# Transformer block with two gated FFNs and an attention-and-pooling mixer

A Trainium2 kernel in Tile, and a series of changes to it. Each change is traced through the code, then its result is given.

The kernel runs a gated FFN, a mixer that joins attention with windowed pooling, a second gated FFN and a final norm over 512 tokens of width 1024. Weights arrive in chunks through `fetch`, are split into `hi` and `lo` float32r parts, and `mm3` makes a product from three matmuls on those parts. TensorE accumulates into eight PSUM banks, handed out by `nb` or named directly, while VectorE, ScalarE and GpSimd do the norms, rope, softmax, pooling and gating between matmul steps, in part through hooks keyed by `k`. SBUF is reused by giving new tiles the tags of finished ones in pools with `bufs=1`, so each new tile waits until the last access of the old one. Within one tile the recorded reads and writes order the engines, and the queues follow the order in which the code is written under `tc.manual_schedule()`.

## The inputs

The reference program's inputs, by name, type and shape:

~~~text
x: float32 [1, 512, 1024]
c: float32 [1, 1024]
positions: int32 [1, 512]
w_ada: float32 [1, 1024, 9216]
b_ada: float32 [1, 9216]
g_norm_ffn1: float32 [1, 1024]
w_ffn1_in: float32 [1, 1024, 5632]
w_ffn1_out: float32 [1, 2816, 1024]
g_norm_mix: float32 [1, 1024]
w_in: float32 [1, 1024, 4608]
w_pool: float32 [1, 4, 64, 64]
pool_scale: float32 [1, 256]
w_pool_branch: float32 [1, 256, 1024]
w_attn_branch: float32 [1, 256, 1024]
w_out: float32 [1, 1024, 1024]
g_norm_ffn2: float32 [1, 1024]
w_ffn2_in: float32 [1, 1024, 5632]
w_ffn2_out: float32 [1, 2816, 1024]
g_final: float32 [1024]
~~~

## The kernel

This version passes the check below. Parts that the changes do not touch are left out, as marked.

~~~python
from contextlib import ExitStack
import numpy as np
import concourse.bass as bass
import concourse.tile as tile
from concourse import mybir
F32 = mybir.dt.float32
F32R = mybir.dt.float32r
I32 = mybir.dt.int32
AF = mybir.ActivationFunctionType
OP = mybir.AluOpType
P = 128
T = 512
HT = 256
D = 1024
KT = 8
DFF = 2816
FT = DFF // P
EPS = 1e-6
NEG = -1.0e30
CW = 1024
POOL_W = (2, 4, 8, 16)
ROPE_THETA = 10000.0
HEAD_DIM = 64
TWO_PI = 2.0 * np.pi
# ... lines 25 to 34 left out
def _fmajor(w, cols):
    k = w.shape[0] // P
    return w[:, cols].reshape(k, P, len(cols)).transpose(1, 0, 2).reshape(P, -1)
def _tiles(*starts):
    return [np.arange(s, s + P) for s in starts]
def _blocks(w, c0, c1, j):
    rows = (w[:D // 2], w[D // 2:])
    return [np.concatenate([_fmajor(rows[i], x) for x in _tiles(c + j * P, c + j * P + P)], axis=1)
            for i, c in ((0, c0), (0, c1), (1, c1), (1, c0))]
# ... lines 44 to 59 left out
POOLED = np.concatenate([np.arange(64) + 64 * g for g in (0, 2, 1, 3)])
# ... lines 61 to 63 left out
    def qk(g):
        for base in (256, 1024):
            for hp in (0, 1):
                ch.append(_fmajor(w_in, base + (4 * g + 2 * hp) * 64 + np.arange(P)))
# ... lines 68 to 88 left out
FIRST = 4
RING = 7 * 1024 + 128
SHIFT = 16
PLAIN = {0: 6, 2: 4}
PARTS = ((0, 4), (4, 8), (8, 12), (12, 16), (16, 22))
NH = 6
MERGED = (6, 7, 0, 1, 2, 3, 4, 5)
GATES = (2560, 3584)
def pairs_before(n, part):
    k1 = PARTS[part][1]
    return k1 if part + 1 == len(PARTS) or (n == 2 and part == 0) else k1 + 2
def chunk_widths():
    outs = [D] * (KT // 2 * (len(PARTS) - 1)) + [(FT - PARTS[-1][0]) * P] * KT
    f1 = [2 * FIRST * P] * KT + [D] * (2 * (FT - FIRST)), outs
    mix = [D] * 24 + [4 * P] * 2 + ([D] * 4 + [4 * P] * 2) * (KT // 2 - 1) + [D] * KT
    return f1, mix, ([D] * (2 * FT), outs)
class Kernel:
    def __init__(self, ctx, tc, a, out):
        self.ctx, self.tc, self.nc, self.a, self.out = ctx, tc, tc.nc, a, out
        self.build()
# ... lines 109 to 138 left out
        def shift(i):
            self.shifted.update(range(len(self.order) - i, len(self.order)))
# ... lines 141 to 176 left out
    def fetch(self, n=None):
        n = len(self.order) - 1 if n is None else min(n, len(self.order) - 1)
        while self.fetched <= self.order[n][1]:
            i = self.fetched
            name, off, w = self.loads[i]
            free = self.small if self.small is not None and w <= T else self.free
            if not free:
                break
            src = self.a[name][off:off + P * w].rearrange("(p n) -> p n", p=P)
            self.buf[i] = free.pop(0)
            for c in self.pieces(i, w):
                self.nc.sync.dma_start(self.buf[i][:, c], src[:, c])
            self.fetched += 1
    def pieces(self, i, w):
        return [slice(0, w)] if i else [slice(0, w // 2), slice(w // 2, w)]
    def source(self, x):
        return self.buf[x[1]] if x[0] == "raw" else self.X[x[1]]
# ... lines 194 to 200 left out
    def unit(self, i):
        return self.units.get(i, P)
# ... lines 203 to 217 left out
    def split(self, n):
        self.split_lo()
        while self.done <= min(n, len(self.order) - 1) and self.split_hi():
            self.split_lo()
# ... lines 222 to 263 left out
    def look(self, ahead=3):
        if self.held is not None:
            return
        self.fetch()
        self.split(self.pos + ahead)
    def take(self):
        i = self.pos
        self.split(i)
        assert self.done > i
        self.pos += 1
        u, res = self.unit(i), []
        for o, c in self.at[i]:
            for x in range(o, o + c.stop - c.start, u):
                res.append((self.hi[:, x:x + u], self.lo[:, x:x + u]))
        return res
    def mm3(self, ps, hi, lo, uh, ul, start, stop):
        M = self.nc.tensor.matmul
        M(ps, hi, uh, start=start, stop=False)
        M(ps, hi, ul, start=False, stop=False)
        M(ps, lo, uh, start=False, stop=stop)
    def settle(self, bank, hi, uh):
        self.nc.tensor.matmul(bank[:, :HT - SHIFT], hi, uh[:, SHIFT:HT], start=True, stop=True, skip_group_check=True)
    def nb(self):
        b = self.banks[self.bi % len(self.banks)]
        self.bi += 1
        return b
    def ada_fetch(self, j, n=1):
        t = self.ada_free.pop(0) if self.ada_free is not None else self.adaw.tile([P, D], F32, name="ada")
# ... lines 292 to 308 left out
    def ada_fin(self, which, j0, j1, g=None):
# ... lines 310 to 314 left out
        elif which == "half":
            nc.vector.tensor_scalar(m, m, 0.5, None, op0=OP.mult)
    def bg(self):
        if self.ada_next >= self.ada_stop:
            return
        self.bg_fetch()
        self.ada_do(self.ada_next)
        self.ada_next += 1
        self.bg_fetch()
        s, k = divmod(self.ada_next, 8)
        if k == 0:
            s -= 1
            kind = ("shift", "scale", None)[s % 3]
            if s % 3 == 2:
                kind = "gate" if s == 5 else "half"
            self.ada_fin(kind, 8 * s, 8 * s + 8, self.g(s // 3))
    def bg_fetch(self):
        while self.ada_ahead < min(self.ada_stop, self.ada_next + self.ada_depth) and self.ada_free != []:
            self.ada_fetch(self.ada_ahead)
            self.ada_ahead += 1
    def g(self, n):
        return self.vecs[:, 72 + 8 * n:80 + 8 * n]
    def sumsq(self, m, src):
        nc = self.nc
        if m == 0:
            nc.scalar.activation(self.acc, src, AF.Square)
            return lambda: None
        s = self.tp.tile([P, T], F32, name="ut")
        nc.scalar.activation(s, src, AF.Square)
        return lambda: nc.vector.tensor_tensor(self.acc, self.acc, s, op=OP.add)
    def stats_t(self, bank, hs, parts=None, between=None):
# ... lines 346 to 355 left out
        self.nc.vector.reciprocal(r, r)
    def spread(self, bank, hs):
        for t in range(hs.start, hs.stop, P):
            self.nc.tensor.matmul(bank[:, t:t + P], self.r4[:, t // P:t // P + 1].to_broadcast([P, P]), self.ident,
                                  start=True, stop=True)
        self.Rn[hs.start] = bank
    def norm_t(self, n, k, hs):
        G = self.mod[:, 24 * n + 8 + k:24 * n + 9 + k]
        t = self.tp.tile([P, T], F32, name="ut")
# ... lines 365 to 367 left out
    def norm_x(self, k, hs, t):
        u = self.Xall.rearrange("p (a h k t) -> p a h k t", a=2, h=2, k=4)[:, k // 4, :, k % 4, :]
        self.nc.scalar.activation(u, t.rearrange("p (h t) -> p h t", h=2), AF.Identity, bias=self.mod[:, k:k + 1], scale=1.0)
    def norm_u(self, n, k, hs, t, rest=True):
        S = self.mod[:, 24 * n + k:24 * n + k + 1]
# ... lines 373 to 379 left out
    def norm_a(self, n, k, hs):
        t = self.norm_t(n, k, hs)
        self.norm_u(n, k, hs, t)
        return t
    def norm_b(self, n, k, hs, t):
        S = self.mod[:, 24 * n + k:24 * n + k + 1]
        self.nc.vector.scalar_tensor_tensor(self.UL[k][:, hs], t[:, hs], S, self.UH[k][:, hs],
                                            op0=OP.add, op1=OP.subtract)
# ... lines 388 to 399 left out
    def tail_step(self, m, hs, bank, gate, s):
        Hm = self.H[m][:, hs]
        self.nc.vector.scalar_tensor_tensor(Hm, bank[:, hs], gate[:, m:m + 1], Hm, op0=OP.mult, op1=OP.add)
        self.nc.scalar.activation(s, Hm, AF.Square)
    def out_tail(self, ms, ksrc, gate, nxt, squares):
        nc = self.nc
        tiles, starts, put = {}, {}, []
# ... lines 407 to 444 left out
    def out_end(self, ms, ksrc, gate):
# ... lines 446 to 451 left out
        def scaled(m, hs):
            nc.scalar.activation(self.O[m][:, hs], self.H[m][:, hs], AF.Copy, scale=self.g(3)[:, m:m + 1])
        def final(e, m, hs, r):
            o = self.O[m][:, hs]
            e.tensor_tensor(o, o, r[:, hs], op=OP.mult)
        def store(m0, m1, hs, queue):
            queue.dma_start(self.out[m0 * P:m1 * P, hs].rearrange("(m p) t -> p m t", p=P), self.OO[:, m0:m1, hs])
        for h, hs in enumerate((A, Bh)):
            for m in ms:
# ... lines 461 to 480 left out
                s = self.tp.tile([P, T], F32, name="ut")[:, :HT]
# ... lines 482 to 496 left out
        def warm(n):
            for _ in range(n):
                nc.tensor.matmul(free[:, :P], self.ones, self.ones, start=True, stop=True)
# ... lines 500 to 537 left out
    def ffn_post(self, j, s, pb):
        nc = self.nc
        h = self.fw.tile([P, T], F32, name=("hf", "u3")[j % 2])
# ... lines 541 to 544 left out
    def ffn_silu(self, j, pa):
        s = self.fw.tile([P, T], F32, name=("sl", "u2")[j % 2])
        self.nc.scalar.activation(s, pa, AF.Silu)
        return s
    def ffn_tile(self):
# ... lines 550 to 554 left out
        return b
    def ffn_pair(self, j, beside=lambda: None):
        pa = self.ffn_tile()
        beside()
# ... lines 559 to 562 left out
    def u_steps(self, n):
        nc, v = self.nc, self.nc.vector
        (a11, a12), (a21, a22) = self.U4
        def add(o, x, y, op):
            return lambda: v.tensor_tensor(o, x, y, op=op)
        def split(i, u):
# ... lines 569 to 571 left out
            return parts if n else lambda: [f() for f in parts]
        def whole(u, k):
            x = slice(k, k + 4)
            hi, lo = (y.rearrange("p (k t) -> p k t", k=KT)[:, x, :HT] for y in (self.UHv, self.ULv))
            return lambda: v.tensor_tensor(u.rearrange("p (k t) -> p k t", k=4), hi, lo, op=OP.add)
# ... lines 577 to 585 left out
    def later(self, n, f):
        self.put.append((self.now + n, f))
    def product(self, bank, u, start, extra=0):
        M = self.nc.tensor.matmul
# ... lines 590 to 599 left out
    def duo(self, j, first, last, extra):
# ... lines 601 to 605 left out
        S = []
# ... lines 607 to 610 left out
        A, B, C = self.nb(), self.nb(), self.nb()
        s = self.fw.tile([P, 2 * T], F32, name="sl")
        c = self.fw.tile([P, 2 * T], F32, name="hf")
        u2, u3, p5 = (self.fw.tile([P, T], F32, name=x) for x in ("u2", "u3", "p5"))
# ... lines 615 to 617 left out
        def mult():
            v.tensor_tensor(c, s, c, op=OP.mult)
        def high():
            copy(self.HHall[:, j % NH * T:(j % NH + 2) * T], c)
        def low():
            x = slice(j % NH * T, (j % NH + 2) * T)
            v.tensor_tensor(self.HLall[:, x], c, self.HHall[:, x], op=OP.subtract)
# ... lines 625 to 672 left out
    def more(self):
        self.ready = True
        self.free += self.rawx[1:]
    def open_ffn(self):
        st = ExitStack()
        fp, self.fw, xp = (st.enter_context(self.tc.tile_pool(name=x, bufs=1)) for x in ("f", "fw", "fx"))
        self.HHall, self.HLall = (fp.tile([P, NH * T], F32R, name=x) for x in ("HI", "HK"))
        self.HH, self.HL = ([x[:, i * T:(i + 1) * T] for i in range(NH)] for x in (self.HHall, self.HLall))
        self.Xall = xp.tile([P, 4 * D], F32, name="X")
# ... lines 682 to 684 left out
    def open_sums(self):
        st = ExitStack()
        bp = st.enter_context(self.tc.tile_pool(name="fs", bufs=1))
        self.S = []
        for i in range(3):
            self.S.append([bp.tile([P, 4 * HT], F32R, name=f"S{x}{i}") for x in "HL"])
        self.S.append([x.rearrange("p (k t) -> p k t", k=KT)[:, :4, HT:] for x in (self.UHv, self.ULv)])
        return st
    def ffn(self, n, j, last=None):
        nc, v = self.nc, self.nc.vector
        gate = self.mod[:, 24 * n + 16:24 * n + 24]
        def beside():
            if n == 0:
                self.bg()
                if part == 0:
                    self.bg()
        for part, (k0, k1) in enumerate(PARTS):
# ... lines 702 to 735 left out
            def ks(m):
                w = self.take()
                self.split_hi()
                return [(hi, lo, *hk[k]) for k, (hi, lo) in enumerate(w)]
            self.look()
            if n == 2:
                self.sums.close()
                op = self.f2.enter_context(self.tc.tile_pool(name="f2o", bufs=1))
                self.OO = op.tile([P, KT * T], F32, name="out").rearrange("p (m t) -> p m t", m=KT)
# ... lines 745 to 769 left out
    def beside_out(self, part):
        if part == 0:
            assert not self.adat
            self.ada_pool.close()
            self.ada_free, self.ada_stop = [self.cs, self.AR], 48
            self.bg_fetch()
            self.sums = self.open_sums()
            self.todo, last = self.splits[:3], self.splits[3]
            self.ready = False
            self.todo.append(self.more)
            return last
        if part == len(PARTS) - 1:
            assert self.ada_next == 48 and not self.adat, self.ada_next
            self.ada_free = None
            self.retired = self.rawx
            self.free = [b for b in self.free if not any(b is x for x in self.rawx)]
# ... lines 786 to 789 left out
    def mix_sums(self, x, slots):
        nc, v = self.nc, self.nc.vector
        b, H, L = self.cs, {}, {}
        def whole(o, k, h):
            hi, lo = (y.rearrange("p (k t) -> p k t", k=KT)[:, k:k + 4, h * HT:(h + 1) * HT] for y in (self.UHv, self.ULv))
            v.tensor_tensor(o.rearrange("p (k t) -> p k t", k=4), hi, lo, op=OP.add)
        def hi(i):
            H[i] = slots[i][0]()
            nc.scalar.activation(H[i], x[i], AF.Copy)
        def lo(i):
            L[i] = slots[i][1]()
            v.tensor_tensor(L[i], x[i], H[i], op=OP.subtract)
        sub = lambda o, y, z: v.tensor_tensor(o, y, z, op=OP.subtract)
        def last():
            u = x[3].rearrange("p (k t) -> p k t", k=4)
            nc.scalar.activation(self.S[3][0], u, AF.Copy)
            sub(self.S[3][1], u, self.S[3][0])
            self.S[:3] = [[H[i], L[i]] for i in range(3)]
        self.S = [None] * 3 + [[y.rearrange("p (k t) -> p k t", k=KT)[:, :4, HT:] for y in (self.UHv, self.ULv)]]
        return [lambda: whole(b, 0, 1), lambda: whole(x[0], 4, 1), lambda: v.tensor_tensor(x[0], x[0], b, op=OP.add),
                lambda: whole(x[1], 0, 0), lambda: sub(x[2], x[1], b), lambda: sub(x[1], x[0], x[1]),
                lambda: (hi(0), whole(x[3], 4, 0)), lambda: lo(0), lambda: sub(x[3], x[3], x[1]), lambda: hi(1),
                lambda: hi(2), lambda: lo(2), lambda: lo(1)], last
    def trig(self):
        nc, v = self.nc, self.nc.vector
        pos = self.a["pos"]
        ang, n, r, cs = (self.tr[:, i * P:i * P + w] for i, w in ((0, P), (1, P), (2, P), (3, 2 * P)))
        for q in range(4):
            nc.sync.dma_start(self.pi[32 * q:32 * q + 32], bass.AP(tensor=pos.tensor, offset=pos.offset + q * P,
                                                                   ap=[[0, 32], [1, P]]))
        magic = 1.5 * 2.0 ** 23
        lim = float(np.nextafter(np.float32(np.pi), np.float32(0)))
        todo = [lambda: v.tensor_copy(ang, self.pi),
                lambda: v.tensor_scalar(ang, ang, self.invf, None, op0=OP.mult),
                lambda: v.tensor_scalar(n, ang, 1.0 / TWO_PI, None, op0=OP.mult),
                lambda: v.tensor_scalar(n, n, magic, None, op0=OP.add),
                lambda: v.tensor_scalar(n, n, -magic, None, op0=OP.add)]
        src = ang
        for c in _cw_parts():
            todo.append(lambda c=c, src=src: v.scalar_tensor_tensor(r, n, -c, src, op0=OP.mult, op1=OP.add))
            src = r
        todo.append(lambda: v.tensor_scalar(r, r, lim, -lim, op0=OP.min, op1=OP.max))
        def sines():
            nc.scalar.activation(cs[:, :P], r, AF.Abs)
            nc.scalar.activation(cs[:, :P], cs[:, :P], AF.Sin, bias=self.hpi, scale=-1.0)
            nc.scalar.activation(cs[:, P:], r, AF.Sin)
        def store():
            for q in range(4):
                nc.sync.dma_start(self.scr2.rearrange("f (s q t) -> f s q t", s=2, q=4)[:, :, q, :],
                                  cs[32 * q:32 * q + 32].rearrange("f (s t) -> f s t", s=2))
        return todo + [sines, lambda: None, store]
    def trig_spread(self):
        for b in range(4):
            self.nc.sync.dma_start(self.cs[32 * b:32 * b + 32], self.scr2)
    def scratch(self, i):
        return self.rt.tile([P, 528], F32, name=f"rt{i}") if i else self.tr[:, :528]
# ... lines 846 to 854 left out
    def rope_b(self, dst, hp, classes, w):
        v = self.nc.vector
        d = dst[:, hp * T:hp * T + T].rearrange("p (c i) -> p c i", c=classes)
        v.tensor_tensor(w, w, self.sin, op=OP.mult)
        v.tensor_tensor(d, d, w.rearrange("p (i c) -> p c i", c=classes), op=OP.add)
    def mm_tile(self, hooks=()):
        hooks = dict(hooks)
        self.look()
        w = self.take()
        b = self.nb()
        for k in range(KT):
            for f in hooks.get(k, ()):
                f()
            self.mm3(b, *w[k], self.UH[k], self.UL[k], k == 0, k == KT - 1)
        return b
    def at_tokens(self, u):
        kind, n, hp = u
        return (1, 2) if kind else (0,), slice(n * P, n * P + P)
    def at_scores(self, u):
# ... lines 874 to 876 left out
        for i, g in enumerate(gs):
            for h in range(2):
# ... lines 879 to 884 left out
                S = self.bS[h][:, 2 * P * hp:2 * P * hp + 2 * P]
                nc.tensor.matmul(S[:, o], q[:, toks], k[:, ks], start=True, stop=True, skip_group_check=True)
    def at_exp(self, u):
        kind, n, hp = u
        nc = self.nc
        p = self.aw.tile([P, T], F32, name="prob")
        nb = self.aw.tile([P, 2], F32, name="negmax")
# ... lines 892 to 897 left out
        for h in range(2):
            cs = slice(h * 256 + c0, h * 256 + 256)
            S = self.bS[h][:, 2 * P * hp + c0:2 * P * hp + 2 * P]
# ... lines 901 to 908 left out
    def at_turn(self, u):
# ... lines 910 to 917 left out
        pt = self.aw.tile([P, T], F32, name="probT")
# ... lines 919 to 924 left out
    def at_values(self, u):
# ... lines 926 to 935 left out
        if hp == 1:
            o = self.o23.rearrange("p a (i c) -> p a c i", c=4)[:, :, n] if kind else self.o1[:, :, n * P:n * P + P]
            self.nc.vector.tensor_copy(o, self.bO[:, :256].rearrange("p (a i) -> p a i", a=2))
    def at_swap(self):
        nc = self.nc
        nc.sync.dma_start(self.scr.rearrange("(i c) f -> i c f", c=4), self.st)
        nc.sync.dma_start(self.stn, self.scr.rearrange("(n i) f -> i n f", n=4))
    def at_merge(self):
        nc, v = self.nc, self.nc.vector
        st = lambda name: self.stp.tile([P, 16], F32, name=name)
# ... lines 946 to 948 left out
        v.tensor_tensor(r4(M), r4(self.m1), m23, op=OP.max)
        v.tensor_tensor(e1, self.m1, M, op=OP.subtract)
        v.tensor_tensor(r4(e2), m23, r4(M), op=OP.subtract)
        nc.scalar.activation(e1, e1, AF.Exp, scale=0.125)
        nc.scalar.activation(e2, e2, AF.Exp, scale=0.125)
# ... lines 954 to 958 left out
        v.tensor_tensor(self.f[:, :, 4:], r4(e2), r4(d1), op=OP.mult)
    def at_fT(self, bank):
        nc, v = self.nc, self.nc.vector
        for n in range(4):
            nc.tensor.matmul(bank[:8, n * P:n * P + P], self.f[:, n, :], self.ident, start=True, stop=True,
                             skip_group_check=True)
        nc.scalar.activation(self.fT[:8], bank[:8], AF.Copy)
        v.tensor_tensor(self.fT[32:40], bank[:8], self.fT[:8], op=OP.subtract)
    def at_spread(self, banks):
        for i, b in enumerate(banks):
            hp, w = i // 2, i % 2
            self.nc.tensor.matmul(b, self.sel[:, (4 * w + 2 * hp) * 64:(4 * w + 2 * hp + 2) * 64], self.fT, start=True,
                                  stop=True)
    def at_y(self, banks):
        nc, v = self.nc, self.nc.vector
        for hp in range(2):
            x, y = self.o1[:, hp, :], self.o23[:, hp, :]
            v.tensor_tensor(x, x, banks[2 * hp], op=OP.mult)
            v.tensor_tensor(y, y, banks[2 * hp + 1], op=OP.mult)
            v.tensor_tensor(x, x, y, op=OP.add)
            nc.scalar.activation(self.YH[hp], x, AF.Copy)
            v.tensor_tensor(self.YL[hp], x, self.YH[hp], op=OP.subtract)
    def pool_diff(self, t, bank):
        nc, g = self.nc, self.nc.gpsimd
        w0 = POOL_W[2 * t]
        p, a, b = (self.scratch(i) for i in range(3))
        if t:
            p = self.v23.rearrange("p c f -> p (c f)")[:, 2 * T:2 * T + 528]
        d = self.kt[0][:, T * t:T * t + T]
        g.memset(p[:, :16], 0.0)
        nc.scalar.activation(p[:, 16:], bank, AF.Copy)
        src, w, bufs = p, 1, [a, b]
        have = {}
        while w < 2 * w0:
            rows = slice(0, P) if 2 * w <= w0 else slice(64, P)
            o = bufs[0] if src is not bufs[0] else bufs[1]
            g.tensor_tensor(o[rows, 2 * w - 1:], src[rows, 2 * w - 1:], src[rows, w - 1:528 - w], op=OP.add)
            src, w = o, 2 * w
            have[w] = o
        for half, w in ((0, w0), (1, 2 * w0)):
            rows = slice(64 * half, 64 * half + 64)
            s = have[w]
            ic = self.icnt[rows, 16 * t:16 * t + 16]
            g.tensor_scalar(d[rows, 16:], s[rows, 32:], 1.0 / w, None, op0=OP.mult)
            g.tensor_tensor(d[rows, :16], s[rows, 16:32], ic, op=OP.mult)
            g.tensor_tensor(d[rows], d[rows], p[rows, 16:], op=OP.subtract)
        self.pd[t] = d
    def pool_map(self, high, low):
        nc = self.nc
        self.PH, self.PL = high, low
        banks = (self.bO, self.bS[0])
        for t in range(2):
            for r in range(2):
                rows = slice(64 * r, 64 * r + 64)
                nc.tensor.matmul(banks[r][64 * t:64 * t + 64], self.wpool[rows, t * P + 64 * r:t * P + 64 * r + 64],
                                 self.pd[t][rows], start=True, stop=True, skip_group_check=True)
        for r, b in enumerate(banks):
            sc = self.vecs[:, 104 + r:105 + r]
            nc.scalar.activation(self.PH[r], b, AF.Copy, scale=sc)
            nc.vector.scalar_tensor_tensor(self.PL[r], b, sc, self.PH[r], op0=OP.mult, op1=OP.subtract)
    def mix(self):
        nc, tc = self.nc, self.tc
        v, M = nc.vector, nc.tensor.matmul
        self.prob, self.probT, self.pd = {}, {}, {}
        self.ready = False
        self.ti = 0
        outer = ExitStack()
        mp = outer.enter_context(tc.tile_pool(name="mx", bufs=1))
        x = [mp.tile([P, D], F32, name=n) for n in ("PH", "YL", "YH")]
        two = lambda n: [t[:, i * T:(i + 1) * T] for t in [mp.tile([P, D], F32R, name=n)] for i in range(2)]
        wide = lambda pool, n: lambda: pool.tile([P, D], F32R, name=n)
        ma = outer.enter_context(tc.tile_pool(name="ma", bufs=1))
        with tc.tile_pool(name="rt", bufs=1) as self.rt, tc.tile_pool(name="aw", bufs=2) as self.aw, \
                tc.tile_pool(name="stp", bufs=1) as self.stp:
            self.qt = [ma.tile([P, 2 * T], F32, name=f"q{g}") for g in range(3)]
            self.kt = [ma.tile([P, 2 * T], F32, name=f"k{g}") for g in range(3)]
            self.v1 = ma.tile([P, D], F32, name="v1").rearrange("p (n f) -> p n f", n=4)
            self.v23 = ma.tile([P, 4, T], F32, name="v23")
            self.o1 = ma.tile([P, 2, T], F32, name="o1")
            self.o23 = self.qt[0].rearrange("p (a t) -> p a t", a=2)
            self.st, self.stn, self.f = (self.stp.tile([P, 4, 8], F32, name=x) for x in ("st", "stn", "f"))
            self.fT, self.sel = (self.stp.tile([64, T], F32R, name=x) for x in ("fT", "sel"))
            self.m1, self.l1 = (self.stp.tile([P, 16], F32, name=x) for x in ("m1", "l1"))
            masks = ma.tile([P, 3 * P], F32, name="masks")
            nc.sync.dma_start(masks, self.a["cst"][:, 163:547])
            self.mask = [masks[:, :256], masks[:, 128:]]
            self.wpool = ma.tile([P, 2 * P], F32, name="wpool")
            nc.sync.dma_start(self.wpool, self.a["wpool"])
            bk = [self.nb() for _ in range(4)]
            self.head(1, bk, AF.Exp)
            uf = mp.tile([P, D], F32, name="uc")
            self.ada_free, self.ada_stop, self.ada_depth = [self.AR, uf], 61, 2
            self.bg_fetch()
            to = [(self.qt[0], 0), (self.qt[0], 1), (self.kt[0], 0), (self.kt[0], 1)]
            sw = [self.qt[2][:, :T], self.qt[2][:, T:], self.kt[2][:, :T], self.kt[2][:, T:]]
            for i in range(4):
                self.rope_a(bk[i], *to[i], 1, self.v23[:, i, :], sw[i])
            free = [b for b in self.B if b not in bk]
            self.banks, self.bi = free[:3], 0
            self.bS, self.bT, self.bO = bk[:2], bk[2:], free[3]
            self.look(1)
            self.held = self.pos
            w = self.take() + self.take()
            self.look(2)
            for n in range(4):
# ... lines 1064 to 1076 left out
                if n == 1:
                    self.ada_free += [self.v23.rearrange("p n f -> p (n f)")[:, i * D:(i + 1) * D] for i in range(2)]
                if n:
                    self.bg()
                if n == 2:
                    self.ada_free = [t for t in self.ada_free if t is not uf]
            self.held = None
            pipe = [[], []]
            def hooks(new, extra=(), between=()):
                sc, old = pipe
                todo = [(self.at_values, old), (self.at_turn, sc), (lambda f: f(), between), (self.at_scores, new),
                        (self.at_exp, new)]
                h = {5: [lambda f=f, u=u: f(u) for f, us in todo for u in us]}
                for k, f in extra:
                    h.setdefault(k, []).append(f)
                pipe[0], pipe[1] = list(new), sc
                return h
            todo = [x for n in range(4) for x in ([(0, n, hp) for hp in range(2)], [])]
            rest = []
            for g in (1, 2):
                for dst in (self.qt[g], self.kt[g]):
                    for hp in range(2):
                        b = self.mm_tile(hooks(todo.pop(0), rest + [(7, self.bg)]))
                        rt = [self.scratch(2 * i + hp)[:, :T] for i in range(2)]
                        self.rope_a(b, dst, hp, 4, *rt)
                        rest = [(6, lambda dst=dst, hp=hp, w=rt[1]: self.rope_b(dst, hp, 4, w))]
            g23 = [[(1, c, hp) for hp in range(2)] for c in range(4)]
            uc = {}
            def by_class(c):
                uc[c] = (ma if c % 2 else mp).tile([P, D], F32R, name="v1" if c % 2 else "uc")
                nc.scalar.activation(uc[c].rearrange("p (k i) -> p k i", k=KT),
                                     self.UHv.rearrange("p (k i c) -> p c k i", k=KT, c=4)[:, c], AF.Copy)
            b = self.mm_tile(hooks([], rest + [(3, self.bg), (6, lambda: by_class(0)), (7, self.bg)]))
            self.pool_diff(0, b)
            assert self.ada_next == 61 and not self.adat, self.ada_next
            v4 = []
            def half(i):
                if not v4:
                    v4.append(ma.tile([P, 2 * D], F32R, name="v23"))
                return v4[0][:, i * D:(i + 1) * D]
            sums, last = self.mix_sums(x + [self.qt[2]], [[wide(ma, "k2"), wide(mp, "uc")],
                                       [wide(ma, "v1"), wide(ma, "k0")], [lambda: half(0), lambda: half(1)]])
            nxt = lambda: sums.pop(0)()
            b = self.mm_tile(hooks(g23[0], [(2, lambda: by_class(1)), (3, nxt), (7, nxt)]))
            self.pool_diff(1, b)
            self.held = self.pos
            w = [x for _ in range(4) for x in self.take()]
            for c in range(4):
                mid = [lambda c=c: by_class(c + 1)] if c in (1, 2) else []
                hk = hooks(g23[c + 1], [(2, nxt), (7, nxt)] if c < 2 else (), mid) if c < 3 else \
                    hooks([], [(2, self.at_swap), (2, nxt), (3, nxt), (6, nxt)])
                b = self.nb()
                for k in range(KT):
                    for f in hk.get(k, ()):
                        f()
                    (hi, lo), uh = w[k], uc[c][:, k * P:k * P + P]
                    M(b, uh, hi, start=k == 0, stop=False)
                    M(b, uh, lo, start=False, stop=False)
                    M(b, self.UL[k][:, c::4], hi, start=False, stop=k == KT - 1)
                    if k == 4:
                        self.split(self.pos + c)
                        self.fetch()
                v.tensor_copy(self.v23[:, c, :], b)
            self.held = None
            gates = [self.mm_tile(hooks([], [(5, self.at_merge), (7, nxt)]))]
            v.memset(self.fT.bitcast(F32), 0.0)
            v.tensor_tensor(self.sel.rearrange("p (j d) -> p j d", j=8),
                            *(self.ident[:64, r:r + 8, None].to_broadcast([64, 8, 64]) for r in (0, 32)), op=OP.add)
            pool_map = lambda: self.pool_map(two("PH"), two("PL"))
            gates.append(self.mm_tile({1: [nxt], 3: [nxt], 6: [pool_map, lambda: self.at_fT(self.bS[1])]}))
            rest = [b for b in self.banks if b not in gates] + [self.bS[0]]
            spread = [self.bS[1], self.bO] + self.bT
            self.banks, self.bi = gates + rest + spread, 2
            gates.append(self.mm_tile({1: [nxt], 4: [lambda: self.at_spread(spread)]}))
            self.YH, self.YL = two("YH"), two("YL")
            self.at_y(spread)
            gates.append(self.mm_tile())
            assert not sums
        self.merge_out(gates, last, ma)
        outer.close()
    def gate_duo(self, s, c, p5, last, rest):
        nc, v = self.nc, self.nc.vector
        copy = lambda o, x: nc.scalar.activation(o, x, AF.Copy)
        T1, T2 = slice(0, HT), slice(HT, T)
        blk = lambda ks, t: [(self.UH[k][:, t], self.UL[k][:, t]) for k in ks]
        lo4, hi4 = range(4), range(4, 8)
        S = lambda i: [tuple(x[:, k * HT:(k + 1) * HT] for x in self.S[i]) for k in range(4)] if i < 3 else blk(lo4, T2)
        A, B, C = self.nb(), self.nb(), self.nb()
        q = lambda x, h: x.rearrange("p (j h t) -> p j h t", j=2, h=2)[:, :, h, :]
        r = lambda x: x.rearrange("p (j t) -> p j t", j=2)
        sig = lambda o, x: nc.scalar.activation(o, x, AF.Sigmoid)
        for i, (bank, u, start) in enumerate(((A, lambda: blk(lo4, T1), True), (B, lambda: S(0), True),
                                              (A, lambda: S(1), False), (C, lambda: blk(hi4, T1), False),
                                              (A, lambda: S(2), False), (B, lambda: S(3), False),
                                              (A, lambda: blk(hi4, T2), False))):
            if i == 6:
                v.tensor_tensor(q(c, 1), q(c, 1), r(p5), op=OP.add)
            self.look(4)
            if not i:
                rest(2)
            self.product(bank, u(), start, not i)
            if i == 0:
                copy(C, A)
                if last:
                    last()
            elif i == 1:
                copy(p5, B)
                rest()
            elif i == 2:
                copy(q(c, 0), r(A))
            elif i == 3:
                sig(q(s, 0), r(C))
            elif i == 4:
                copy(q(c, 1), r(A))
            elif i == 6:
                sig(q(s, 1), r(A))
                v.tensor_tensor(q(c, 0), r(B), q(c, 0), op=OP.add)
        sig(c, c)
    def merge_out(self, ready, last, ma):
        nc, tc = self.nc, self.tc
        v = nc.vector
        with tc.tile_pool(name="mg", bufs=1) as mg:
            sc = [mg.tile([P, 2 * T], F32, name=x) for x in ("gs", "gc")]
            p5, raw = mg.tile([P, T], F32, name="p5"), mg.tile([P, D], F32, name="raw")
            self.free.append(raw)
            self.small = [self.tr[:, :T], mg.tile([P, T], F32, name="narrow")]
            self.smalls = list(self.small)
            self.X, self.retired = [self.AR, self.cs], []
            self.ready = True
            MH, ML = {}, {}
            def place(t, *ms):
                for i, m in enumerate(ms):
                    MH[m], ML[m] = t[:, 2 * i * T:(2 * i + 1) * T], t[:, (2 * i + 1) * T:(2 * i + 2) * T]
            tile_of = lambda pool, n, w=2: pool.tile([P, w * T], F32R, name=n)
            def branch(m):
                gp, ga = (x[:, m % 2 * T:(m % 2 + 1) * T] for x in sc)
                self.look()
                if rest:
                    do()
                w = self.take()
                pb, ab = self.nb(), self.nb()
                for b, xh, xl, o in ((pb, self.PH, self.PL, 0), (ab, self.YH, self.YL, 2)):
                    for k in range(2):
                        self.mm3(b, *w[o + k], xh[k], xl[k], k == 0, k == 1)
                def merge():
                    v.tensor_tensor(gp, gp, pb, op=OP.mult)
                    v.tensor_tensor(ga, ga, ab, op=OP.mult)
                    v.tensor_tensor(gp, gp, ga, op=OP.add)
                def parts():
                    nc.scalar.activation(MH[m], gp, AF.Copy)
                    v.tensor_tensor(ML[m], gp, MH[m], op=OP.subtract)
                rest.extend([merge, parts])
            def sigmoids():
                for i, b in enumerate(ready):
                    nc.scalar.activation(sc[i % 2][:, i // 2 * T:(i // 2 + 1) * T], b, AF.Sigmoid)
            rest = [sigmoids]
            do = lambda n=1: [rest.pop(0)() for _ in range(n)]
            place(tile_of(ma, "q1"), 6)
            place(tile_of(ma, "k1"), 7)
            for j in MERGED[::2]:
                if j < 6:
                    if j == 4:
                        self.retired = [raw]
                        self.free = [b for b in self.free if b is not raw]
                    self.gate_duo(*sc, p5, last, do)
                    last = None
                for m in (j, j + 1):
                    if m < 4:
                        place(tile_of(*((ma, "q0"), (ma, "o1"), (mg, "m3"), (ma, "q2"))[m]), m)
                    elif m == 4:
                        place(tile_of(ma, "v23", 4), 4, 5)
                    branch(m)
            self.ready = False
            self.ada_free, self.ada_stop, self.ada_depth = [ma.tile([P, D], F32, name=x) for x in ("k0", "k2", "v1")], 72, 2
            self.bg_fetch()
            gate = self.mod[:, 40:48]
            def ks(m):
                self.look()
                w = self.take()
                return [(*w[k], MH[k], ML[k]) for k in MERGED]
# ... lines 1257 to 1265 left out
            for m in range(5):
                if m > 1:
                    bs.append(self.nb())
                    for k, x in enumerate(ks(m)):
                        self.mm3(bs[m], *x, k == 0, k == KT - 1)
                v.scalar_tensor_tensor(self.H[m], bs[m], gate[:, m:m + 1], self.H[m], op0=OP.mult, op1=OP.add)
                self.sumsq(m, self.H[m])()
                for _ in range((3, 3, 2, 2, 1)[m]):
                    self.bg()
            assert self.ada_next == 72 and not self.adat, self.ada_next
            self.ada_free = None
            self.banks, self.bi = self.B[:6], 0
            self.out_tail((5, 6, 7), ks, gate, 2, lambda m: sc[m % 2][:, m // 6 * T:(m // 6 + 1) * T])
    def build(self):
        nc, tc, ctx, a = self.nc, self.tc, self.ctx, self.a
        ctx.enter_context(tc.manual_schedule())
        per = ctx.enter_context(tc.tile_pool(name="per", bufs=1))
        self.tp = ctx.enter_context(tc.tile_pool(name="tp", bufs=3))
        psum = ctx.enter_context(tc.tile_pool(name="psum", bufs=1, space=bass.MemoryType.PSUM))
        self.plan()
        tl = lambda n, w, dt=F32: per.tile([P, w], dt, name=n)
        self.free = [tl(f"raw{i}", CW) for i in range(3)]
        self.hi, self.lo = tl("whi", RING, F32R), tl("wlo", RING, F32R)
        self.vecs = tl("vecs", 106)
        self.Hall = tl("H", KT * T)
        self.H = [self.Hall[:, k * T:(k + 1) * T] for k in range(KT)]
        tl("pad0", 16)
        self.UHv = tl("UH", KT * T, F32R)
        cst, self.eps = tl("cst", 163), tl("eps", 1)
        tl("pad1", 16)
        self.ULv = tl("UL", KT * T, F32R)
        self.UH, self.UL = ([x[:, k * T:(k + 1) * T] for k in range(KT)] for x in (self.UHv, self.ULv))
        self.AR = tl("AR", 2 * T)
        self.acc, self.R = self.AR[:, :T], self.AR[:, T:]
        self.mod, self.part = tl("mod", 72), tl("part", 1)
        self.hpi, self.r4 = tl("hpi", 1), tl("r4", 4)
        self.cond = tl("cond", D)
        self.ones = tl("ones", P)
        self.invf, self.sign, self.icnt, self.ident = cst[:, 0:1], cst[:, 1:2], cst[:, 3:35], cst[:, 35:163]
        self.cst = cst
        self.cs = tl("cs", 2 * T)
        self.cos, self.sin = self.cs[:, :T], self.cs[:, T:]
        tl("pad", 32)
        self.tr, self.pi = tl("tr", 5 * P), tl("pi", P, I32)
        self.B = [psum.tile([P, T], F32, name=f"bank{i}") for i in range(8)]
        self.banks, self.bi = self.B[:6], 0
        self.adat = {}
        self.todo = []
        dram = ctx.enter_context(tc.tile_pool(name="dram", bufs=1, space=bass.MemoryType.DRAM))
        self.scr = dram.tile([T, 8], F32, name="scr")
        self.scr2 = dram.tile([32, 2 * T], F32, name="scr2")
        self.ada_free, self.ada_depth = None, 3
        with self.open_ffn():
            self.ada_pool = ExitStack()
            self.adaw = self.ada_pool.enter_context(tc.tile_pool(name="f1a", bufs=4))
# ... lines 1321 to 1328 left out
    def startup(self):
        nc, a = self.nc, self.a
        v, M = nc.vector, nc.tensor.matmul
        def warm(n, x):
            for _ in range(n):
                M(self.B[5][:, :P], self.ones, x[:, :P], start=True, stop=True)
        nc.scalar.preload_act_table(AF.Silu)
        v.memset(self.ones, 1.0)
        warm(5, self.ones)
        row = self.X[0]
        v.memset(row, 0.0)
        v.memset(self.eps, EPS)
        v.memset(self.hpi, float(np.pi / 2))
        nc.sync.dma_start(self.cond[0:1, :], a["c"])
        for k in range(0, KT, 2):
            two = slice(k * T, (k + 2) * T)
            nc.sync.dma_start(self.Hall[:, two], a["xT"][:, two])
        self.ada_fetch(0)
        nc.sync.dma_start(self.vecs, a["vecs"])
        self.ada_fetch(8, 2)
        nc.sync.dma_start(self.cst, a["cst"][:, :163])
        self.fetch(0)
        self.ada_fetch(1)
# ... lines 1352 to 1357 left out
        for i in range(2):
            v.tensor_copy(self.cond[:, i * T:(i + 1) * T], self.B[i])
        def part(s, first, last):
            for n in range(4):
                M(self.B[7][:, n * P:(n + 1) * P], s[:, n * P:(n + 1) * P], self.ones, start=first and n == 0, stop=last,
                  skip_group_check=True)
        acc = [self.acc, self.R]
        for k in range(KT):
            s = acc[k] if k < 2 else self.tp.tile([P, T], F32, name="ut")
# ... lines 1367 to 1386 left out
        def scale(k):
            m = self.mod[:, 8 + k:9 + k]
            v.scalar_tensor_tensor(m, m, g[:, k:k + 1], b1[:, k:k + 1], op0=OP.mult, op1=OP.add)
# ... lines 1390 to 1450 left out
def lay_inputs(x, c, positions, w_ada, b_ada, g_norm_ffn1, w_ffn1_in, w_ffn1_out, g_norm_mix, w_in, w_pool,
               pool_scale, w_pool_branch, w_attn_branch, w_out, g_norm_ffn2, w_ffn2_in, w_ffn2_out, g_final):
    A = np.asarray
# ... lines 1454 to 1475 left out
def kernel(**inputs):
# ... lines 1477 to 1480 left out
    aps = {n: nc.dram_tensor(n, v.shape, mybir.dt.from_np(v.dtype), kind="ExternalInput").ap()
           for n, v in arrays.items()}
    out = nc.dram_tensor("out_0_dram", (D, T), F32, kind="ExternalOutput").ap()
# ... lines 1484 to 1488 left out
~~~

## The check

Each version is built for the chip and then run in the instruction-level simulator with its race detector on. The run must end, and the outputs must be finite and agree with the reference within bounds. A version can fail by a data race (a PSUM bank conflict among them), a semaphore race, a deadlock, NaN or inf, wrong values, a read of memory that it has not written, or a refusal by the build. The simulator fills memory that was never written with NaN and refuses most reads of bytes that still belong to an earlier tile. Tile gives a tile its slot at its first write; tiles of one tag take their slots in the order in which the code first writes them, while other ready work may be reordered; a deadlock over slots is found when the kernel is built.

## Change 1, to the kernel above

~~~diff
--- before.py
+++ after.py
@@ -977,7 +977,8 @@
             v.tensor_tensor(y, y, banks[2 * hp + 1], op=OP.mult)
             v.tensor_tensor(x, x, y, op=OP.add)
             nc.scalar.activation(self.YH[hp], x, AF.Copy)
-            v.tensor_tensor(self.YL[hp], x, self.YH[hp], op=OP.subtract)
+        for hp in range(2):
+            v.tensor_tensor(self.YL[hp], self.o1[:, hp, :], self.YH[hp], op=OP.subtract)
     def pool_diff(self, t, bank):
         nc, g = self.nc, self.nc.gpsimd
         w0 = POOL_W[2 * t]
@@ -1121,9 +1122,13 @@
             self.pool_diff(1, b)
             self.held = self.pos
             w = [x for _ in range(4) for x in self.take()]
+            def clear():
+                v.memset(self.fT.bitcast(F32), 0.0)
+                v.tensor_tensor(self.sel.rearrange("p (j d) -> p j d", j=8),
+                                *(self.ident[:64, r:r + 8, None].to_broadcast([64, 8, 64]) for r in (0, 32)), op=OP.add)
             for c in range(4):
                 mid = [lambda c=c: by_class(c + 1)] if c in (1, 2) else []
-                hk = hooks(g23[c + 1], [(2, nxt), (7, nxt)] if c < 2 else (), mid) if c < 3 else \
+                hk = hooks(g23[c + 1], [(2, nxt), (7, nxt)] if c < 2 else [(2, clear)], mid) if c < 3 else \
                     hooks([], [(2, self.at_swap), (2, nxt), (3, nxt), (6, nxt)])
                 b = self.nb()
                 for k in range(KT):
@@ -1139,20 +1144,20 @@
                 v.tensor_copy(self.v23[:, c, :], b)
             self.held = None
             gates = [self.mm_tile(hooks([], [(5, self.at_merge), (7, nxt)]))]
-            v.memset(self.fT.bitcast(F32), 0.0)
-            v.tensor_tensor(self.sel.rearrange("p (j d) -> p j d", j=8),
-                            *(self.ident[:64, r:r + 8, None].to_broadcast([64, 8, 64]) for r in (0, 32)), op=OP.add)
             pool_map = lambda: self.pool_map(two("PH"), two("PL"))
             gates.append(self.mm_tile({1: [nxt], 3: [nxt], 6: [pool_map, lambda: self.at_fT(self.bS[1])]}))
             rest = [b for b in self.banks if b not in gates] + [self.bS[0]]
             spread = [self.bS[1], self.bO] + self.bT
             self.banks, self.bi = gates + rest + spread, 2
-            gates.append(self.mm_tile({1: [nxt], 4: [lambda: self.at_spread(spread)]}))
+            at = [t[:, i * T:(i + 1) * T] for t in (self.qt[1], self.kt[1]) for i in range(2)]
+            sig = lambda i: lambda: nc.scalar.activation(at[i], gates[i], AF.Sigmoid)
+            gates.append(self.mm_tile({1: [nxt, sig(0)], 2: [sig(1)], 4: [lambda: self.at_spread(spread)]}))
             self.YH, self.YL = two("YH"), two("YL")
             self.at_y(spread)
-            gates.append(self.mm_tile())
+            gates.append(self.mm_tile({1: [sig(2)]}))
+            sig(3)()
             assert not sums
-        self.merge_out(gates, last, ma)
+        self.merge_out(at, last, ma)
         outer.close()
     def gate_duo(self, s, c, p5, last, rest):
         nc, v = self.nc, self.nc.vector
@@ -1210,6 +1215,7 @@
             tile_of = lambda pool, n, w=2: pool.tile([P, w * T], F32R, name=n)
             def branch(m):
                 gp, ga = (x[:, m % 2 * T:(m % 2 + 1) * T] for x in sc)
+                sp, sa = (gp, ga) if m < 6 else (ready.pop(0), ready.pop(0))
                 self.look()
                 if rest:
                     do()
@@ -1219,20 +1225,17 @@
                     for k in range(2):
                         self.mm3(b, *w[o + k], xh[k], xl[k], k == 0, k == 1)
                 def merge():
-                    v.tensor_tensor(gp, gp, pb, op=OP.mult)
-                    v.tensor_tensor(ga, ga, ab, op=OP.mult)
+                    v.tensor_tensor(gp, sp, pb, op=OP.mult)
+                    v.tensor_tensor(ga, sa, ab, op=OP.mult)
                     v.tensor_tensor(gp, gp, ga, op=OP.add)
                 def parts():
+                    if m > 5:
+                        place(tile_of(ma, ("q1", "k1")[m % 2]), m)
                     nc.scalar.activation(MH[m], gp, AF.Copy)
                     v.tensor_tensor(ML[m], gp, MH[m], op=OP.subtract)
                 rest.extend([merge, parts])
-            def sigmoids():
-                for i, b in enumerate(ready):
-                    nc.scalar.activation(sc[i % 2][:, i // 2 * T:(i // 2 + 1) * T], b, AF.Sigmoid)
-            rest = [sigmoids]
+            rest = []
             do = lambda n=1: [rest.pop(0)() for _ in range(n)]
-            place(tile_of(ma, "q1"), 6)
-            place(tile_of(ma, "k1"), 7)
             for j in MERGED[::2]:
                 if j < 6:
                     if j == 4:
~~~

The change applies the gate sigmoids inside `mix`, into `self.qt[1]` and `self.kt[1]`, places the tiles of `MH` and `ML` 6 and 7 later, and moves the `fT` and `sel` setup earlier. Two things are to be checked: whether `at_scores` has finished with `qt[1]` and `kt[1]` before `sig` writes them, and whether `merge` reads each `at` slice before `parts` writes the new "q1" or "k1".

`at_scores` runs on the `new` units of `hooks` at `k` 5. The last units, `g23[3]`, are passed at class 2; class 3 and the first gate tile pass `[]`. `sig(0)` and `sig(1)` come in the third gate tile, `sig(2)` in the fourth and `sig(3)` after it. They write the existing tiles, so the recorded reads order them. The new tiles of `mix_sums` use tags "k2", "uc", "v1", "k0" and "v23", so nothing displaces `qt[1]` or `kt[1]`.

`branch(6)` pops both halves of `qt[1]`, and `branch(7)` both halves of `kt[1]`. `rest` is first in, first out: `branch(7)` runs `merge` of 6, then `rest(2)` in `gate_duo` runs `parts` of 6 and `merge` of 7, and `rest()` runs `parts` of 7. Each new "q1" or "k1" tile is first written in its `parts`, behind both reads of the old one, so each slot is released ahead of its wait.

`clear` at class 2 precedes `at_fT` in the second gate tile, and the moved `YL` subtraction reads an unchanged `o1`.

Verdict: it passes the check.

Result: the version passed the check.

## Change 2, on top of change 1

~~~diff
--- before.py
+++ after.py
@@ -808,7 +808,7 @@
         self.S = [None] * 3 + [[y.rearrange("p (k t) -> p k t", k=KT)[:, :4, HT:] for y in (self.UHv, self.ULv)]]
         return [lambda: whole(b, 0, 1), lambda: whole(x[0], 4, 1), lambda: v.tensor_tensor(x[0], x[0], b, op=OP.add),
                 lambda: whole(x[1], 0, 0), lambda: sub(x[2], x[1], b), lambda: sub(x[1], x[0], x[1]),
-                lambda: (hi(0), whole(x[3], 4, 0)), lambda: lo(0), lambda: sub(x[3], x[3], x[1]), lambda: hi(1),
+                lambda: (hi(0), whole(x[3], 4, 0)), lambda: lo(0), lambda: (hi(1), sub(x[3], x[3], x[1])),
                 lambda: hi(2), lambda: lo(2), lambda: lo(1)], last
     def trig(self):
         nc, v = self.nc, self.nc.vector
@@ -1110,6 +1110,8 @@
             b = self.mm_tile(hooks([], rest + [(3, self.bg), (6, lambda: by_class(0)), (7, self.bg)]))
             self.pool_diff(0, b)
             assert self.ada_next == 61 and not self.adat, self.ada_next
+            self.ada_free, self.ada_stop, self.ada_depth = [self.AR], 64, 1
+            self.bg_fetch()
             v4 = []
             def half(i):
                 if not v4:
@@ -1118,7 +1120,7 @@
             sums, last = self.mix_sums(x + [self.qt[2]], [[wide(ma, "k2"), wide(mp, "uc")],
                                        [wide(ma, "v1"), wide(ma, "k0")], [lambda: half(0), lambda: half(1)]])
             nxt = lambda: sums.pop(0)()
-            b = self.mm_tile(hooks(g23[0], [(2, lambda: by_class(1)), (3, nxt), (7, nxt)]))
+            b = self.mm_tile(hooks(g23[0], [(2, lambda: by_class(1)), (3, nxt)]))
             self.pool_diff(1, b)
             self.held = self.pos
             w = [x for _ in range(4) for x in self.take()]
@@ -1126,10 +1128,11 @@
                 v.memset(self.fT.bitcast(F32), 0.0)
                 v.tensor_tensor(self.sel.rearrange("p (j d) -> p j d", j=8),
                                 *(self.ident[:64, r:r + 8, None].to_broadcast([64, 8, 64]) for r in (0, 32)), op=OP.add)
+            beside = [(1, 7, nxt), (2, 2, nxt), (2, 3, clear), (2, 6, self.bg), (2, 7, nxt), (3, 2, self.at_swap), (3, 2, nxt),
+                      (3, 3, nxt), (3, 6, nxt), (3, 7, self.bg)]
             for c in range(4):
                 mid = [lambda c=c: by_class(c + 1)] if c in (1, 2) else []
-                hk = hooks(g23[c + 1], [(2, nxt), (7, nxt)] if c < 2 else [(2, clear)], mid) if c < 3 else \
-                    hooks([], [(2, self.at_swap), (2, nxt), (3, nxt), (6, nxt)])
+                hk = hooks(g23[c + 1] if c < 3 else [], [(k, f) for n, k, f in beside if n == c], mid)
                 b = self.nb()
                 for k in range(KT):
                     for f in hk.get(k, ()):
@@ -1143,9 +1146,9 @@
                         self.fetch()
                 v.tensor_copy(self.v23[:, c, :], b)
             self.held = None
-            gates = [self.mm_tile(hooks([], [(5, self.at_merge), (7, nxt)]))]
+            gates = [self.mm_tile(hooks([], [(2, nxt), (5, self.at_merge), (7, nxt)]))]
             pool_map = lambda: self.pool_map(two("PH"), two("PL"))
-            gates.append(self.mm_tile({1: [nxt], 3: [nxt], 6: [pool_map, lambda: self.at_fT(self.bS[1])]}))
+            gates.append(self.mm_tile({1: [self.bg, nxt], 3: [nxt], 6: [pool_map, lambda: self.at_fT(self.bS[1])]}))
             rest = [b for b in self.banks if b not in gates] + [self.bS[0]]
             spread = [self.bS[1], self.bO] + self.bT
             self.banks, self.bi = gates + rest + spread, 2
@@ -1272,9 +1275,10 @@
                     for k, x in enumerate(ks(m)):
                         self.mm3(bs[m], *x, k == 0, k == KT - 1)
                 v.scalar_tensor_tensor(self.H[m], bs[m], gate[:, m:m + 1], self.H[m], op0=OP.mult, op1=OP.add)
-                self.sumsq(m, self.H[m])()
-                for _ in range((3, 3, 2, 2, 1)[m]):
+                add = self.sumsq(m, self.H[m])
+                for _ in range((2, 2, 2, 2, 0)[m]):
                     self.bg()
+                add()
             assert self.ada_next == 72 and not self.adat, self.ada_next
             self.ada_free = None
             self.banks, self.bi = self.B[:6], 0
~~~

The change reschedules the `mix_sums` steps, joins `hi(1)` with a subtraction, and moves three `bg` steps from `merge_out` into `mix`, using `self.AR`. Two things are to be checked: whether `hi(1)` first writes its "v1" tile only after the last matmul reading `uc[3]`, and whether the `bg` calls bring `ada_next` to 64 and release `self.AR` before `merge_out` uses it as `self.X[0]`.

Tag "v1" of `ma` has one slot, used in turn by `self.v1`, `uc[1]`, `uc[3]` and `H[1]`. `hi(1)` is in the ninth of 12 steps. `nxt` runs once beside `g23[0]`, then 0, 1, 2 and 3 times in classes 0 to 3: seven steps. The first gate tile runs step eight at `k` 2 and step nine at `k` 7. The matmuls on `uc[3]` are class 3's, all eight `k` written before that tile, so the slot is released ahead of `hi(1)`. Its input `x[1]` is final at step six, and the joined subtraction only reads it. Two more steps and then one make 12, so `assert not sums` holds.

`bg` raises `ada_next` by one. From 61, the calls at class 2 `k` 6, class 3 `k` 7 and the second gate tile `k` 1 reach 64, the new `ada_stop`, so no fetch past block 63 goes to `self.AR`. `merge_out` starts two gate tiles later, and the recorded accesses order its use of `self.X[0]` behind block 63. There `(2, 2, 2, 2, 0)` adds 8, which gives the asserted 72.

Verdict: it passes the check.

Result: the version passed the check.

## Change 3, on top of change 1

~~~diff
--- before.py
+++ after.py
@@ -1186,7 +1186,6 @@
                     last()
             elif i == 1:
                 copy(p5, B)
-                rest()
             elif i == 2:
                 copy(q(c, 0), r(A))
             elif i == 3:
@@ -1204,8 +1203,6 @@
             sc = [mg.tile([P, 2 * T], F32, name=x) for x in ("gs", "gc")]
             p5, raw = mg.tile([P, T], F32, name="p5"), mg.tile([P, D], F32, name="raw")
             self.free.append(raw)
-            self.small = [self.tr[:, :T], mg.tile([P, T], F32, name="narrow")]
-            self.smalls = list(self.small)
             self.X, self.retired = [self.AR, self.cs], []
             self.ready = True
             MH, ML = {}, {}
~~~

The change drops the `rest()` call after the second product in `gate_duo` and the separate `self.small` buffers that `merge_out` set up for narrow chunks. Two things are to be checked: whether every pending `parts` reads its `gp` slice of `sc` before `gate_duo` overwrites `s`, and whether `fetch` can serve the narrow chunks from `self.free` in time for each `take`.

`branch(6)` and `branch(7)` each append a `merge` and a `parts` to `rest`, and `branch(7)` runs one `do()`, so `rest` enters the first `gate_duo` as `parts` 6, `merge` 7, `parts` 7. `rest(2)` at `i` 0 removes the first two, and no other call in `gate_duo` is left to remove the third. `sig(q(s, 0), r(C))` and `sig(q(s, 1), r(A))` then overwrite all 1024 columns of `s`, which is `sc[0]`. The `gp` of 7 is columns 512 to 1023 of it. `branch(0)` runs `parts` 7 in its `do()`, so `MH[7]` and `ML[7]` receive a gate's sigmoid instead of the merged product. The same count repeats: `parts` 1 and `parts` 3 run after the next two calls of `gate_duo`. The accesses are ordered as written, so there is no race, only wrong data for `w_out`'s matmuls.

`fetch` copies a narrow chunk's `w` columns whichever list supplies the buffer. A list without a buffer makes it `break`, and `split_hi` guards that with `assert self.fetched > self.order[i][1]`. A shortage would stop the build there; the wrong output comes from the late `parts`.

Verdict: it gives wrong values.

Result: the version gave wrong values.

~~~text
output 0 (1, 512, 1024): relative error 5.024e-01 (under 2e-2 is asked for); farthest at (0, 170, 303): 3.4383132457733154 for -1.708269715309143
~~~
